# A change to a kernel

A Trainium2 kernel in raw Bass. Each change is traced through the code before it is run; then its result is given, and at the end why.

## The inputs

From the reference program:

~~~python
D_MODEL = 1024
BATCH = 1
SEQ = 256
DEPTH = 2
CHUNK = 64
N_MEM = 256
EPS = 1e-6
MASK_VALUE = -1e30
D_MIX = D_MODEL
HG_HEADS = 4
HG_DIM = D_MIX // 4 // HG_HEADS
D_A = HG_HEADS * HG_DIM
D_B = D_MIX // 4
CONV_W = 3
CONV_GROUPS = 4
D_C = D_MIX - D_A - D_B
MLA_HEADS = 8
MLA_V = D_C // MLA_HEADS
MLA_NOPE = 64
MLA_ROPE = 32
Q_LORA = D_MODEL // 4
KV_LORA = D_MODEL // 8
ROPE_THETA = 10000.0
Q_BLOCK = 128
SPLIT_SIZES = (D_A, D_A, D_A, D_A, D_B, D_B, D_B, Q_LORA, KV_LORA, MLA_ROPE)
D_IN = 4 * D_A + 3 * D_B + Q_LORA + KV_LORA + MLA_ROPE
XA_HEADS = 4
XA_DIM = D_MODEL // XA_HEADS
N_GROUPS = 4
EXPERTS_PER_GROUP = 8
N_EXPERTS = N_GROUPS * EXPERTS_PER_GROUP
TOP_K = 2
D_EXPERT = D_MODEL // 4
kernel_name = 'hybrid_chunk_causal_block'
~~~

The reference program's inputs, by name, type and shape:

~~~text
x: float32 [1, 256, 1024]
mem: float32 [1, 256, 1024]
positions: int32 [1, 256]
norm_mix: float32 [2, 1024]
w_in: float32 [2, 1024, 2208]
hgrn_lower_bounds: float32 [2, 256]
hgrn_norm: float32 [2, 64]
conv_w: float32 [2, 3, 256]
conv_norm: float32 [2, 256]
mla_q_norm: float32 [2, 256]
mla_w_uq: float32 [2, 256, 768]
mla_kv_norm: float32 [2, 128]
mla_w_ukv: float32 [2, 128, 1024]
mla_out_norm: float32 [2, 512]
w_out: float32 [2, 1024, 1024]
norm_cross: float32 [2, 1024]
norm_mem: float32 [2, 1024]
xa_wq: float32 [2, 1024, 1024]
xa_wk: float32 [2, 1024, 1024]
xa_wv: float32 [2, 1024, 1024]
xa_wo: float32 [2, 1024, 1024]
norm_ffn: float32 [2, 1024]
router_group_w: float32 [2, 1024, 4]
router_group_b: float32 [2, 4]
router_expert_w: float32 [2, 4, 1024, 8]
router_expert_b: float32 [2, 4, 8]
expert_w_gate: float32 [2, 32, 1024, 256]
expert_w_up: float32 [2, 32, 1024, 256]
expert_w_down: float32 [2, 32, 256, 1024]
final_norm: float32 [1024]
~~~

## The kernel

This version passes the check below. Parts that the changes do not touch are left out, as marked.

~~~python
from contextlib import ExitStack
import numpy as np
import concourse.bass as bass
from concourse import mybir
F32 = mybir.dt.float32
I32 = mybir.dt.int32
U8 = mybir.dt.uint8
U32 = mybir.dt.uint32
ALU = mybir.AluOpType
ACT = mybir.ActivationFunctionType
AX = mybir.AxisListType
P = 128
L = 2
S = 256
D = 1024
T = S // P
# ... lines 17 to 22 left out
MH, NOPE, ROPE, MV = 8, 64, 32, 64
# ... lines 24 to 26 left out
XH, XD = 4, 256
NG, EG = 4, 8
NE = NG * EG
# ... lines 30 to 32 left out
QUAD = 4
RING = 6
UNIT = 4096
LEVELS = 4
WARM_UP = 10
LEAST_BLOCK = 8
UNIT_DMAS = 1
LOADED = 16 * UNIT_DMAS
# ... lines 41 to 56 left out
def unit_width(n):
    name, w, n0, n1, rows = UNITS[n]
    chunks = {"uq": 2, "ukv": 1}.get(name, KC)
    return chunks * (n1 - n0)
UNIT_AT = [0]
for _n in range(len(UNITS)):
    UNIT_AT.append(UNIT_AT[-1] + P * unit_width(_n))
QUADS_PER_STEP = 1
UNITS_PER_QUAD = 6
STEP_UNITS = QUADS_PER_STEP * UNITS_PER_QUAD
DRAIN = 6
EARLY = 6
EARLY_QUAD = 1
EARLY_ORDER = ((2, 0, 1, 3, 4), (0, 1, 5, 3, 2, 4))
assert STEP_UNITS % RING == 0
MOE_STEPS = NE // QUAD // QUADS_PER_STEP
EXPERT_UNITS = NE // QUAD * UNITS_PER_QUAD
PARTED = [EXPERT_UNITS - 3, EXPERT_UNITS - 2, EXPERT_UNITS - 1]
QUADS = MOE_STEPS * QUADS_PER_STEP
# ... lines 76 to 89 left out
    for at, unit in enumerate(units_in_use_order(lay)):
# ... lines 91 to 132 left out
    before = RING_ORDER[n - RING][1] if RING <= n < len(RING_ORDER) else None
    return HALVED_BEHIND.index(before) if before in HALVED_BEHIND else None
# ... lines 135 to 150 left out
def shape_tables():
# ... lines 152 to 165 left out
    half = ROPE // 2
# ... lines 167 to 210 left out
def hybrid_trunk(nc, tables, level_masks, a, out):
    with ExitStack() as ctx:
        def sb(name, shape, dt=F32, stack=ctx):
            return stack.enter_context(nc.sbuf_tensor(name, shape, dt))
        def sem(name):
            return ctx.enter_context(nc.semaphore(name))
# ... lines 217 to 225 left out
        result = early[5][:, 0:T * D].rearrange("p (t d) -> p t d", t=T)
# ... lines 227 to 238 left out
        lb_tmp = sb("lb_tmp", [P, 4, 2])
        ss = sb("ss", [P, 5])
        ms = sb("ms", [P, 2])
        rs0 = sb("rs0", [P, 2])
        rs = sb("rs", [P, 2])
        nt = sb("nt", [P, 2])
        minus_half = sb("minus_half", [P, 2])
# ... lines 246 to 259 left out
        with ExitStack() as st:
# ... lines 261 to 268 left out
            gate = sb("gate", [P, 2, S], F32, st)
            small = sb("small", [P, 64], F32, st)
            with ExitStack() as s1:
# ... lines 272 to 277 left out
                ql = sb("ql", [P, 2, S], F32, s1)
# ... lines 279 to 291 left out
        with ExitStack() as st:
            sb("early_rest_experts", [P, EARLY_REST], F32, st)
            hn = sb("hn", [P, T, KC, P], F32, st)
# ... lines 295 to 305 left out
            later_place = sb("later_place", [P, T, NE], F32, st)
        behind_mixer = TABLES["blk64"][0]
        last_gain = [ropeT.rearrange("p a s -> p (a s)"), tab[:, behind_mixer:behind_mixer + D // 2]]
# ... lines 309 to 316 stand in the diff
                  "r_exp": 2, "r_exp_e": 2, "r_chosen": 2, "ffn_rstd": 2, "first_slots": 1,
                  "half_done": 2, "half_kept": 3}
        M = {n: sem(n) for n in counts}
        def in_layer(lay, name, n):
            return lay * counts[name] + n
        pe_job, act_emptied, dve_emptied = sem("pe_job"), sem("act_emptied"), sem("dve_emptied")
        of_experts = ["rounds", "sel_written", "comb_written", "m_gather", "m_up", "m_turn", "m_down", "m_scatter",
                      "xt_ready", "silu", "hid_ready", "turned", "ya_ready", "yv_ready"]
        EXPERTS = [{n: sem(f"{n}{lay}") for n in of_experts} for lay in range(L)]
        LATER_ROUNDS = [{n: sem(f"later_{n}{lay}") for n in [n for n in of_experts if n not in ("rounds", "m_scatter")] + ["places_moved"]} for lay in range(L)]
# ... lines 327 to 330 left out
        early_in = [sem(f"early_in{n}") for n in range(EARLY)]
        unit_free = sem("unit_free")
        early_free = sem("early_free")
        half_free = sem("half_free")
# ... lines 335 to 340 stand in the diff
        xT_in = sem("xT_in")
        tables_in = sem("tables_in")
        params_in = sem("params_in")
# ... lines 344 to 361 left out
        last_rstd = sem("last_rstd")
        first_scaled = sem("first_scaled")
        second_scaled = sem("second_scaled")
        stored = sem("stored")
# ... lines 366 to 369 left out
        def _(sp):
# ... lines 371 to 375 left out
            def load_early(lay, n):
                behind = len(EARLY_ORDER[lay]) - EARLY_ORDER[lay].index(n)
                dst, src = expert_unit(lay, (EARLY_QUAD + 1) * UNITS_PER_QUAD - behind, early[n])
                sp.dma_start(dst, src).then_inc(early_in[n], 16)
            def load_quarter_early(lay, n, quarter):
                behind = len(EARLY_ORDER[lay]) - EARLY_ORDER[lay].index(n)
                dst, src = expert_unit(lay, (EARLY_QUAD + 1) * UNITS_PER_QUAD - behind, early[n])
                x = slice(quarter * UNIT // 4, (quarter + 1) * UNIT // 4)
                sp.dma_start(dst[:, x], src[:, x]).then_inc(early_in[n], 16)
            def static_unit(base, n):
# ... lines 386 to 388 left out
                if before == "in_b" and of == 0:
                    k = UNIT_NUMBER[NEXT_AHEAD]
                    src = fixed_units[1:2, UNIT_AT[k]:UNIT_AT[k + 1]].rearrange("l (p x) -> p (l x)", p=P)
# ... lines 392 to 407 left out
                if halved(n) is not None:
                    sp.wait_ge(half_free, len(HALVED_BEHIND) * of + halved(n) + 1)
                    dst, src = expert_unit(lay, name, ring[slot])
                    sp.dma_start(dst[:, 0:UNIT // 2], src[:, 0:UNIT // 2]).then_inc(half_in[halved(n)], 16)
                    sp.wait_ge(unit_free, base + (n + 1))
                    sp.dma_start(dst[:, UNIT // 2:UNIT], src[:, UNIT // 2:UNIT]).then_inc(unit_in[slot], 16)
# ... lines 414 to 422 left out
                if isinstance(name, int):
                    dst, src = expert_unit(lay, name, ring[slot])
                else:
                    k = UNIT_NUMBER[name]
                    dst = ring[slot][:, 0:unit_width(k)]
                    src = fixed_units[lay:lay + 1, UNIT_AT[k]:UNIT_AT[k + 1]].rearrange("l (p x) -> p (l x)", p=P)
                sp.dma_start(dst, src).then_inc(unit_in[slot], 16)
            def load_again(lay, k):
                n = early_buffer(lay, k)
# ... lines 432 to 440 stand in the diff
                for unit in units_of_quads(lay, quads):
                    if PLACED[lay][unit] is None:
                        static_unit(base, RING_AT[unit])
                    elif unit[1] >= (EARLY_QUAD + 1) * UNITS_PER_QUAD:
                        load_again(lay, unit[1])
            def step_units(base, lay, j):
                for u in range(STEP_UNITS):
                    slot = (LATER_ROUNDS_AT[lay] + u) % RING
                    sp.wait_ge(unit_free, base + (LATER_ROUNDS_AT[lay] + u + 1))
                    dst, src = expert_unit(lay, j * STEP_UNITS + u, ring[slot])
                    sp.dma_start(dst, src).then_inc(unit_in[slot], 16)
            sp.wait_ge(unit_free, 1)
            first = fixed_units[0, UNIT_AT[0]:UNIT_AT[1]].rearrange("(p h x) -> p h x", p=P, h=2)
            for n in range(2):
                half = slice(n * KC // 2 * S, (n + 1) * KC // 2 * S)
                sp.dma_start(memN.rearrange("p c s -> p (c s)")[:, half], a["mem_turned"][:, half]).then_inc(memT_in[n], 16)
                sp.dma_start(ring[0][:, half], first[:, n]).then_inc(part_in[0] if n == 0 else unit_in[0], 16)
# ... lines 458 to 464 left out
            for lay in range(L):
# ... lines 466 to 473 left out
                sp.sem_inc(sp_took, 1)
# ... lines 475 to 478 left out
                            step_units(base_j, lay, j2)
                            sp.reg_add(issued, issued, STEP_UNITS)
# ... lines 481 to 491 stand in the diff
            ring_base = pe.alloc_register("ring_base")
            pe.reg_mov(ring_base, 0)
            pe.sem_inc(unit_free, RING)
# ... lines 495 to 498 left out
            def begin(name, of=None):
                of = lay if of is None else of
                n = INDEX[of, name]
                m = last_in_bank(n)
                if m is not None:
                    wait_emptied(JOBS[m][0], JOBS[m][1])
                return bank[JOBS[n][3]]
# ... lines 506 to 617 left out
            def up(E, q, base, units, free_before, part=range(4), first=False, parted=False):
                for n in part:
# ... lines 620 to 625 left out
                    for c in range(2):
# ... lines 627 to 633 left out
                        if n == 0 and c == 0 and free_before is not None:
                            pe.wait_ge(E["m_down"], q * 2)
                            pe.sem_inc(free_before, 1)
# ... lines 637 to 640 left out
            def turn(E, q, odd, free_up, behind_job=None):
# ... lines 642 to 644 left out
                pe.sem_inc(free_up, 1)
                of_hid, of_comb = bank[2][:, 256 - 256 * odd:512 - 256 * odd], bank[2][:, 256 * odd:256 * odd + 256]
                for c in range(2):
                    pe.transpose(of_hid[:, c * P:c * P + P], hid[:, c * P:c * P + P], ident)
                pe.wait_ge(E["comb_written"], q + 1)
                for t in range(T):
# ... lines 651 to 657 stand in the diff
                    number, buffer, loads = units[n]
                    if next_gathered:
                        pe.wait_ge(E["xt_ready"], (q + 1) * 2 + (n + 1))
                    w = down_view(unit_memory(base, number, buffer, loads))
                    for c in range(2):
                        for e in range(QUAD):
# ... lines 664 to 667 left out
                        if n == 1 and c == 0:
                            pe.wait_ge(E["m_down"], q * 2 + 1)
                            pe.sem_inc(freed(units[0][1]), 1)
                    mm.then_inc(E["m_down"], 1)
            def add_rows(E, q, odd, t, n):
                pe.wait_ge(E["ya_ready"] if n == 0 else E["yv_ready"], q + 1)
                mm = pe.matmul(sums(t, n)[:, :], turned[:, 4 * odd + t], yy[:, n * 512:n * 512 + 512],
                               start=False, stop=False, skip_group_check=True)
                if "m_scatter" in E:
                    mm.then_inc(E["m_scatter"], 1)
# ... lines 678 to 697 stand in the diff
                x = slice(j % 2 * S, j % 2 * S + S)
                pe.matmul(sums(t, j // 2)[:, x], turned[:, 4 * (q % 2) + t], yy[:, j * S:j * S + S],
                          start=False, stop=True, skip_group_check=True).then_inc(E["m_scatter"], 1)
            def add_last_quarters(E, j):
                for t in range(T):
                    add_last_quarter(E, j, t)
            def last_down_and_scatter(E, units):
                pe.wait_ge(E["turned"], QUADS)
# ... lines 706 to 709 left out
                add_last_quarters(E, 0)
                if lay < L - 1:
                    last_quarter(E, units, 2)
                    add_last_quarters(E, 1)
                    last_quarter(E, units, 3)
                    add_last_quarters(E, 2)
                    add_last_quarters(E, 3)
# ... lines 717 to 726 stand in the diff
            def spread_rstd(n, diagonals):
                pe.matmul(bank[7][:, n * S:(n + 1) * S], tb("ones"), diagonals, start=True, stop=True).then_inc(rows_turned, 1)
            lay = 0
# ... lines 730 to 732 left out
            o = begin("xk0")
            w = slot_view("xk0")
            for c in range(KC):
                if c % 2 == 0:
                    pe.wait_ge(mem_gained, c // 2 + 1)
                if c == 0:
                    pe.wait_ge(part_in[0], LOADED)
# ... lines 740 to 762 left out
            for lay in range(L):
# ... lines 764 to 926 left out
                for n in range(2):
                    o = begin(f"mo{n}")
                    for t in range(T):
                        for k in range(4):
                            hx = 4 * n + k
                            dst = o[64 * (k % 2):64 * (k % 2) + 64, (k // 2) * S + t * P:(k // 2) * S + (t + 1) * P]
# ... lines 933 to 1015 left out
                def router(o, t, n):
                    after(f"ffn_xt{2 * t + n}")
                    for c in range(4 * n, 4 * n + 4):
                        mm = pe.matmul(o[:, 0:NG + NE], fT[:, c, t * P:t * P + P], w_rout[:, c], start=(c == 0), stop=(c == KC - 1))
                    return mm
                def last_transposes():
                    for half, o in enumerate((begin("ffn_xt3"), opened("xout3"))):
                        if half == 0:
                            pe.wait_ge(M["half_kept"], in_layer(lay, "half_kept", 1))
                        else:
                            wait_emptied(lay, "xout3")
                        for c in (2 * half, 2 * half + 1):
                            mm = pe.transpose(o[:, c % 2 * P:c % 2 * P + P], h[:, 1, (4 + c) * P:(5 + c) * P], ident)
                        mm.then_inc(pe_job if half else M["half_done"], 1)
# ... lines 1030 to 1042 left out
                pe.wait_ge(M["params"], in_layer(lay, "params", 32))
                o = begin("router0")
                router(o, 0, 0)
# ... lines 1046 to 1057 stand in the diff
                pe.wait_ge(M["first_slots"], in_layer(lay, "first_slots", 1))
                wait_emptied(lay, "places0")
                gather_chunks(0, range(KC))
                o = begin("places1")
# ... lines 1062 to 1064 left out
                pe.wait_ge(M["normed"], in_layer(lay, "normed", 6))
# ... lines 1066 to 1149 left out
        def _(act):
            steps = [0]
            def tick():
                steps[0] += 1
                return 1
            def settle():
                act.wait_ge(M["act_step"], steps[0])
            def job(name, of=None):
                n = INDEX[lay if of is None else of, name]
                act.wait_ge(pe_job, n + 1)
                return bank[JOBS[n][3]]
# ... lines 1161 to 1172 left out
            def sum_squares(src, junk, t, ready=None):
                for n in range(2):
                    if ready:
                        act.wait_ge(dve_emptied, emptied(lay, f"{ready}{2 * t + n}"))
                    half = slice(n * D // 2, (n + 1) * D // 2)
                    act.activation(junk[:, half], src[:, t, half], ACT.Square, scale=D ** -0.5,
                                   accum_out=ss[:, 2 * t + n:2 * t + n + 1]).then_inc(M["sumsq"], 1)
            def sum_squares_by_halves(junk):
                for n in range(2):
                    half = slice(n * D // 2, (n + 1) * D // 2)
# ... lines 1183 to 1199 left out
            def keep_memory(of, name):
# ... lines 1201 to 1205 left out
                else:
                    o = job(name, 0)
                    for t in range(T):
                        act.activation(vv[:, t, S * n:S * n + S], o[:, t * S:(t + 1) * S], ACT.Copy,
                                       scale=mem_rs[:, t:t + 1]).then_inc(M["act_step"], tick())
# ... lines 1211 to 1236 left out
            for lay in range(L):
                E = EXPERTS[lay]
                row = slice(lay, lay + 1)
                act.dma_start(w_rout.rearrange("p c n -> p (c n)"), a["router_w"][row].rearrange("l p n -> p (l n)")).then_inc(M["params"], 16)
                act.dma_start(b_rout[:, :], a["router_b"][row].broadcast_to([P, NG + NE])).then_inc(M["params"], 16)
# ... lines 1242 to 1250 left out
                else:
                    for t in range(T):
                        act.wait_ge(M["normed"], in_layer(lay, "normed", t + 1))
                        for n in range(2):
                            act.activation(h[:, t, 512 * n:512 * n + 512], sums(t, n)[:, :], ACT.Copy).then_inc(h_back, 1)
# ... lines 1256 to 1262 stand in the diff
                def exp_level(lv):
                    act.wait_ge(M["diff"], in_layer(lay, "diff", lv + 1))
                    if lv == 0:
                        act.activation(flat(ql), flat(dl), ACT.Exp).then_inc(M["expdiff"], 1)
                        act.activation(flat(kl), flat(dl), ACT.Exp, scale=-1.0).then_inc(M["expdiff"], 1)
# ... lines 1268 to 1274 stand in the diff
                copy_out("c", flat(cu))
                exp_level(3)
                copy_out("cq", flat(lat[:, 0:2]))
                act.wait_ge(M["qk_state"], in_layer(lay, "qk_state", 1))
                act.wait_ge(pe_job, INDEX[lay, f"lv{LEVELS - 1}o"] + 1)
                act.activation(flat(ql), flat(bcum), ACT.Exp).then_inc(M["act_step"], tick())
                act.activation(flat(kl), flat(dl), ACT.Exp).then_inc(M["expdiff"], 1)
# ... lines 1282 to 1287 left out
                act.activation(rl[:, 0], o[:, 0:S], ACT.Ln, bias=tb("eps"), scale=1.0 / 256).then_inc(M["act_step"], tick())
                act.activation(rl[:, 1], o[:, S:2 * S], ACT.Ln, bias=tb("eps"), scale=1.0 / 128).then_inc(act_emptied, 1)
                settle()
                act.wait_ge(act_emptied, emptied(lay, "latss"))
                act.activation(flat(rl), flat(rl), ACT.Exp, scale=-0.5).then_inc(M["lat_rstd"], 1)
# ... lines 1293 to 1337 left out
                def exponentials(t):
                    for n in range(2 * t, 2 * t + 2):
                        act.wait_ge(M["x_max"], in_layer(lay, "x_max", n + 1))
                        o = job(f"xs{n}")
                        for k in range(2):
                            x = 2 * n + k
                            i = act.activation(pr[:, n // 2, 2 * (n % 2) + k], o[:, k * S:(k + 1) * S], ACT.Exp, bias=xsm[:, x:x + 1],
                                               scale=XD ** -0.5, accum_out=xsm[:, 8 + x:9 + x])
# ... lines 1346 to 1386 left out
                def keep_last_quarter(E, j):
                    act.wait_ge(E["m_down"], (QUADS - 1) * 2 + j + 1)
                    act.activation(yy[:, j * S:j * S + S], bank[j][:, 0:S], ACT.Copy).then_inc(E["ya_ready"], 1)
                def sum_squares_of_sums(E, t, n, x, added, into):
                    act.wait_ge(E["m_scatter"], 4 * (QUADS - 1) + added)
                    act.activation(hn[:, t, 4 * n:4 * n + 4].rearrange("p c k -> p (c k)")[:, x], sums(t, n)[:, x], ACT.Square, scale=D ** -0.5,
                                   accum_out=ss[:, into:into + 1]).then_inc(M["sumsq"], 1)
# ... lines 1394 to 1403 left out
                for q in range(QUADS):
# ... lines 1405 to 1408 left out
                    if q + 1 == QUADS:
# ... lines 1410 to 1413 left out
                        for t in range(T):
                            sum_squares_of_sums(E, t, 0, both, T + t + 1, 2 * t)
                        if lay < L - 1:
                            for t in range(T):
                                sum_squares_of_sums(E, t, 1, both, 3 * T + t + 1, 2 * t + 1)
                    else:
                        first_outputs(E, q)
                    if q + 1 == DRAIN:
# ... lines 1422 to 1440 stand in the diff
            def tick():
                steps[0] += 1
                return 1
            def settle():
                dve.wait_ge(M["dve_step"], steps[0])
            def st(i):
                i.then_inc(M["dve_step"], tick())
            def job(name):
                n = INDEX[lay, name]
                dve.wait_ge(pe_job, n + 1)
                return bank[JOBS[n][3]]
# ... lines 1452 to 1454 left out
            def mean_square(k, t):
                dve.wait_ge(M["sumsq"], in_layer(lay, "sumsq", 2 * (k + t + 1) if k else T + t + 1))
                dve.tensor_scalar(ms[:, t:t + 1], ss[:, 2 * t:2 * t + 1], ss[:, 2 * t + 1:2 * t + 2], EPS, ALU.add, ALU.add).then_inc(M["meansq"], 1)
                dve.wait_ge(M["meansq"], in_layer(lay, "meansq", k + t + 1))
                st(dve.tensor_scalar(minus_half[:, t:t + 1], ms[:, t:t + 1], -0.5, None, ALU.mult))
            def refine(k, t):
                col = slice(t, t + 1)
# ... lines 1462 to 1544 left out
            for lay in range(L):
# ... lines 1546 to 1564 left out
                else:
                    for t in range(T):
# ... lines 1567 to 1570 left out
                        i.then_inc(M["normed"], 1)
# ... lines 1572 to 1583 left out
                for ct in range(2):
                    st(dve.tensor_scalar(dl[:, ct], dl[:, ct], lb_tab[:, 1, lay, ct:ct + 1], lb_tab[:, 0, lay, ct:ct + 1], ALU.mult, ALU.add))
                settle()
# ... lines 1587 to 1593 stand in the diff
                for ct in range(2):
                    st(dve.tensor_tensor_scan(bcum[:, ct], tb("restart"), dl[:, ct], 0.0, ALU.mult, ALU.add))
                settle()
                def differences(lv):
# ... lines 1598 to 1602 left out
                    if lv == 0:
                        dve.tensor_tensor(d4, b4, r4, ALU.subtract).then_inc(M["diff"], 1)
                    else:
                        st(dve.tensor_tensor(d4, b4, r4, ALU.subtract))
                        settle()
                        dve.scalar_tensor_tensor(flat(dl), flat(dl), -1.0, flat(dl), ALU.mult, ALU.min).then_inc(M["diff"], 1)
                def scale_level(lv):
                    dve.wait_ge(M["expdiff"], in_layer(lay, "expdiff", lv + 2))
# ... lines 1611 to 1614 left out
                    dve.tensor_tensor(flat(kl), flat(kh), flat(dl if lv else kl), ALU.mult).then_inc(M["levels_ready"], 1)
                def keep_level(lv):
                    for odd in range(2):
                        o = job(f"lv{lv}{'eo'[odd]}")
# ... lines 1619 to 1621 left out
                differences(0)
                scale_level(0)
                for lv in range(1, LEVELS):
# ... lines 1625 to 1631 stand in the diff
                    scale_level(lv)
                    keep_level(lv - 1)
                    if lv == 3:
                        dve.wait_ge(act_emptied, emptied(lay, "c"))
                        gone(dve.tensor_tensor(flat(cu), flat(cu), job("hc")[:, :], ALU.mult))
                b4 = flat(bcum).rearrange("p (n k) -> p n k", k=CHUNK)
                dve.wait_ge(M["levels_ready"], in_layer(lay, "levels_ready", LEVELS))
# ... lines 1639 to 1641 left out
                dve.sem_inc(M["qk_state"], 1)
                keep_level(LEVELS - 1)
                dve.wait_ge(dve_emptied, emptied(lay, f"lv{LEVELS - 1}o"))
                dve.sem_inc(M["scores_done"], 1)
                dve.wait_ge(M["expdiff"], in_layer(lay, "expdiff", LEVELS + 2))
# ... lines 1647 to 1650 left out
                dve.sem_inc(M["ktok_scaled"], 1)
# ... lines 1652 to 1729 left out
                for t, mp in enumerate((mp0, mp1)):
                    keys = P * (t + 1)
                    per = 4 if t == 0 else 2
                    for n in range(2 if t == 0 else 4):
                        o = job(f"ms{n if t == 0 else 2 + n}")[:, :].rearrange("p (k s) -> p k s", k=per)
                        dst = mp[:, n * per:(n + 1) * per]
# ... lines 1736 to 1822 left out
                def first_slots(t, written):
                    o = job(f"places{t}")
                    dve.tensor_tensor(sel[:, t], o[:, 0:QUAD].unsqueeze(2).broadcast_to([P, QUAD, SLOTS]),
                                      tb("slots").unsqueeze(1).broadcast_to([P, QUAD, SLOTS]), ALU.is_equal).then_inc(written, 1)
                def keep_places(t):
                    gone(dve.tensor_copy(place[:, t], job(f"places{t}")[:, 0:NE]))
                def add_last_bank():
                    o = job("xout3")
                    for half in range(2):
                        x = slice(D // 2 + half * S, D // 2 + (half + 1) * S)
                        dve.tensor_tensor(h[:, 1, x], h[:, 1, x], o[:, half * S:(half + 1) * S], ALU.add).then_inc(dve_emptied if half else M["half_kept"], 1)
                def keep_last_transposes():
                    for half, of in enumerate(("ffn_xt3", "xout3")):
# ... lines 1836 to 1839 left out
                        c = slice(4 + 2 * half, 6 + 2 * half)
                        dve.tensor_tensor(fT[:, c, P:2 * P], bank[JOBS[INDEX[lay, of]][3]][:, 0:S].rearrange("p (c s) -> p c s", c=2),
                                          gains[:, 3, c].unsqueeze(2).broadcast_to([P, 2, P]), ALU.mult).then_inc(dve_emptied if half else M["half_kept"], 1)
                logits(0)
                keep_transposes("ffn", 3, 1, (0,))
                choose(0)
# ... lines 1846 to 1852 stand in the diff
                keep_last_transposes()
# ... lines 1854 to 1862 stand in the diff
                def slot_matrix(E, q, places, e):
                    dve.tensor_tensor(sel[:, :], places[:, :, e].unsqueeze(3).broadcast_to([P, T, QUAD, SLOTS]),
                                      tb("slots").unsqueeze(1).unsqueeze(1).broadcast_to([P, T, QUAD, SLOTS]),
# ... lines 1866 to 1872 left out
                def keep_inputs(E, q):
                    for half in range(2):
                        dve.wait_ge(E["m_gather"], q * 2 + (half + 1))
                        dve.tensor_tensor(xT[:, 4 * half:4 * half + 4], bank[half][:, :].rearrange("p (c s) -> p c s", c=4),
                                          gains[:, 3, 4 * half:4 * half + 4].unsqueeze(2).broadcast_to([P, 4, P]), ALU.mult).then_inc(E["xt_ready"], 1)
# ... lines 1878 to 1896 left out
                def keep_last_quarter(E, j):
                    dve.wait_ge(E["m_down"], (QUADS - 1) * 2 + j + 1)
                    dve.tensor_copy(yy[:, j * S:j * S + S], bank[j - 2][:, 0:S]).then_inc(E["yv_ready"], 1)
# ... lines 1900 to 1947 left out
                def count_rounds():
# ... lines 1949 to 1958 left out
                    dve.sem_inc(sp_rounds, 1)
                for q in range(QUADS):
# ... lines 1961 to 1970 left out
                    if q + 1 != QUADS:
                        second_outputs(E, q)
                    else:
                        keep_last_quarter(E, 2)
# ... lines 1975 to 1981 stand in the diff
                        later_rounds(LATER_ROUNDS[lay])
                        slot_matrix(E, DRAIN, place, experts(DRAIN))
                        weighted_slots(E, DRAIN, experts(DRAIN))
# ... lines 1985 to 2004 stand in the diff
            pool.wait_ge(rotary_ready, 1)
            pool.memset(ropeT[64:128, 1], 1.0).then_inc(rotary_ready, 1)
# ... lines 2007 to 2016 left out
            pool.sem_inc(angles, 1)
# ... lines 2018 to 2021 left out
def reduced_angles(engine, step, dst, positions, angle, turns, part_of, frequency, quarter, halfpi):
# ... lines 2023 to 2027 left out
    src = angle
    for part in (6.28125, 0.0019340515136718750, 2 * np.pi - 6.28125 - 0.0019340515136718750):
        step(engine.tensor_scalar(part_of, turns, -float(part), None, ALU.mult))
        step(engine.tensor_tensor(dst, part_of, src, ALU.add))
        src = dst
# ... lines 2033 to 2036 left out
def pack_params(a):
    def chunks(x, n):
# ... lines 2039 to 2050 left out
def pack_fixed_units(a):
    half = ROPE // 2
# ... lines 2053 to 2064 left out
    for n, (name, w, n0, n1, rows) in enumerate(UNITS):
# ... lines 2066 to 2069 left out
        else:
            x = x.reshape(L, rows_in // P, P, n1 - n0).transpose(0, 2, 1, 3)
        out[:, UNIT_AT[n]:UNIT_AT[n + 1]] = x.reshape(L, -1)
    return out
def pack_expert_units(a):
    nq = NE // QUAD
    out = np.empty((L, nq, UNITS_PER_QUAD, P, UNIT), np.float32)
# ... lines 2077 to 2083 stand in the diff
_PACKED = ["w_in", "mla_w_uq", "mla_w_ukv", "w_out", "xa_wq", "xa_wk", "xa_wv", "xa_wo",
           "expert_w_gate", "expert_w_up", "expert_w_down"]
def kernel(**inputs):
# ... lines 2087 to 2110 left out
~~~

## The check

Each version is built for the chip and then run in the instruction-level simulator with its race detector on. The run must end, and the outputs must be finite and agree with the reference within bounds. A version can fail by a data race, a semaphore race, a deadlock, NaN or inf, wrong values, a read of memory that it has not written, or a refusal by the build. The simulator fills memory that was never written with NaN and refuses most reads of bytes that still belong to an earlier tile.

## Change 1, to the kernel above

~~~diff
--- before.py
+++ after.py
@@ -309,8 +309,8 @@
         bank = [ctx.enter_context(nc.psum_tensor(f"bank{n}", [P, 512], F32)) for n in range(8)]
         def sums(t, n):
             return bank[4 + 2 * t + n]
-        counts = {"params": 32, "act_step": 0, "dve_step": 0, "sumsq": 13, "meansq": 6, "rstd0": 6, "normed": 6, "sig_q": 1,
-                  "sig_g": 1, "fgate": 1, "logf": 1, "diff": LEVELS, "expdiff": LEVELS + 2, "levels_ready": LEVELS, "qk_state": 1, "ktok_scaled": 1,
+        counts = {"params": 32, "act_step": 0, "dve_step": 0, "sumsq": 13, "meansq": 6, "rstd0": 6, "normed": 6, "sigmoids": 2,
+                  "fgate": 1, "logf": 1, "diff": LEVELS, "expdiff": LEVELS + 2, "levels_ready": LEVELS, "qk_state": 1, "ktok_scaled": 1,
                   "state_ready": 1, "scores_done": 1, "o_sum": 1, "hg_sq": 1, "hg_rstd": 1, "conv_yb": 1, "conv_sq": 1,
                   "conv_rstd": 1, "lat_sq": 1, "lat_rstd": 1, "lat_ready": 1, "kp_turned": 1, "mixed": 3, "mla_k": 1, "mla_q": 1,
                   "mla_neg": 2, "mla_exp": 16, "mla_p": 2, "mla_osq": 2, "mla_rstd": 2, "x_max": 4, "x_exp": 8, "x_p": 2,
@@ -335,6 +335,7 @@
         half_in = [sem(f"half_in{n}") for n in range(len(HALVED_BEHIND))]
         ahead_in = sem("ahead_in")
         memT_in = [sem(f"memT_in{n}") for n in range(2)]
+        last_part_in = sem("last_part_in")
         part_in = [sem(f"part_in{n}") for n in range(len(PARTED))]
         mem_in = sem("mem_in")
         x_in = sem("x_in")
@@ -432,9 +433,14 @@
                 sp.wait_ge(early_free, early_freed_by(lay, k))
                 dst, src = expert_unit(lay, k, early[n])
                 if k in PARTED:
-                    for half in range(2):
-                        x = slice(half * UNIT // 2, (half + 1) * UNIT // 2)
-                        sp.dma_start(dst[:, x], src[:, x]).then_inc(part_in[PARTED.index(k)] if half else early_in[n], 16)
+                    whole = k < EXPERT_UNITS - 1
+                    x = slice(0, UNIT // 2)
+                    sp.dma_start(dst[:, x], src[:, x]).then_inc(early_in[n], 16)
+                    x = slice(UNIT // 2, UNIT if whole else 3 * UNIT // 4)
+                    sp.dma_start(dst[:, x], src[:, x]).then_inc(part_in[PARTED.index(k)], 16)
+                    if not whole:
+                        x = slice(3 * UNIT // 4, UNIT)
+                        sp.dma_start(dst[:, x], src[:, x]).then_inc(last_part_in, 16)
                 else:
                     sp.dma_start(dst, src).then_inc(early_in[n], 16)
             def quads_units(base, lay, quads):
@@ -481,11 +487,11 @@
             base = sp.snap(issued)
             quads_units(base, L - 1, range(DRAIN, QUADS))
             rows_out = out.rearrange("b (t p) d -> p (b t) d", p=P)
+            sp.wait_ge(first_scaled, 1)
+            sp.dma_start(rows_out[:, 0, 0:D // 2], result[:, 0, 0:D // 2]).then_inc(stored, 16)
             for t in range(T):
                 sp.wait_ge(second_scaled, t + 1)
                 sp.dma_start(rows_out[:, t, D // 2:D], result[:, t, D // 2:D]).then_inc(stored, 16)
-                sp.wait_ge(first_scaled, t + 1)
-                sp.dma_start(rows_out[:, t, 0:D // 2], result[:, t, 0:D // 2]).then_inc(stored, 16)
             sp.wait_ge(stored, 16 * 2 * T)
         @block.tensor
         def _(pe):
@@ -651,7 +657,7 @@
                     mm = pe.transpose(of_comb[:, t * P:t * P + P], comb[:, t].rearrange("p e s -> p (e s)"), ident)
                 mm.then_inc(E["m_turn"], 1)
             def down_view(unit):
-                return unit.rearrange("p (h e c x) -> p e c h x", h=2, e=QUAD, c=2)
+                return unit.rearrange("p (h c e x) -> p e c h x", h=2, e=QUAD, c=2)
             def down(E, q, base, units, behind_job=None, next_gathered=False):
                 pe.wait_ge(E["turned"], q + 1)
                 for n in range(2):
@@ -678,20 +684,23 @@
             def scatter(E, q, odd, t):
                 for n in range(2):
                     add_rows(E, q, odd, t, n)
-            def last_quarter(E, units, j):
+            def last_quarter(E, units, j, chunks=range(2)):
                 q = QUADS - 1
                 number, buffer, loads = units[j // 2]
                 w = down_view(unit_memory(None, number, buffer, loads))
-                if j % 2:
+                if j % 2 and 0 in chunks:
                     pe.wait_ge(part_in[1 + j // 2], LOADED * (lay + 1))
-                for c in range(2):
+                for c in chunks:
+                    if j == 3 and c == 1:
+                        pe.wait_ge(last_part_in, LOADED * (lay + 1))
                     for e in range(QUAD):
                         mm = pe.matmul(bank[j % 2][32 * e:32 * e + 32, 0:S], turned[:, 2 + c, 32 * e:32 * e + 32], w[:, e, c, j % 2],
                                        start=(c == 0), stop=(c == 1), tile_position=(0, 32 * e))
                     if j == 2 and c == 0:
                         pe.wait_ge(E["m_down"], q * 2 + 2)
                         pe.sem_inc(freed(units[0][1]), 1)
-                mm.then_inc(E["m_down"], 1)
+                if 1 in chunks:
+                    mm.then_inc(E["m_down"], 1)
             def add_last_quarter(E, j, t):
                 q = QUADS - 1
                 pe.wait_ge(E["ya_ready"] if j < 2 else E["yv_ready"], q + j % 2 + 1)
@@ -717,10 +726,10 @@
                 else:
                     last_quarter(E, units, 2)
                     add_last_quarters(E, 1)
-                    last_quarter(E, units, 3)
-                    for t in range(T):
-                        for j in (2, 3):
-                            add_last_quarter(E, j, t)
+                    last_quarter(E, units, 3, (0,))
+                    add_last_quarters(E, 2)
+                    last_quarter(E, units, 3, (1,))
+                    add_last_quarters(E, 3)
             def keep_busy(into, n):
                 for _ in range(n):
                     pe.matmul(bank[into][:, 0:P], ident, tb("before"), start=True, stop=True)
@@ -1046,12 +1055,12 @@
                 router(o, 0, 1).then_inc(pe_job, 1)
                 raw_transposes(1, 0)
                 to_rows("xout", oT, base, 1, 1, range(3, KC))
+                r1 = begin("router1")
+                router(r1, 1, 0)
                 free_unit("xout3")
+                last_transposes()
                 pe.wait_ge(M["r_chosen"], in_layer(lay, "r_chosen", 1))
                 pe.matmul(begin("places0")[:, 0:NE], tb("before"), chosen[:, 0], start=True, stop=True).then_inc(pe_job, 1)
-                last_transposes()
-                r1 = begin("router1")
-                router(r1, 1, 0)
                 last_of_router(r1)
                 keep_busy(2, 3)
                 pe.wait_ge(M["normed"], in_layer(lay, "normed", 5))
@@ -1256,7 +1265,7 @@
                 for name in FIRST_KEYS_VALUES[4:] if lay == 0 else NEXT_BEHIND_LAYER:
                     keep_memory(lay, name)
                 act.activation(flat(dl), job("f")[:, :], ACT.Exp, scale=-1.0).then_inc(act_emptied, 1)
-                act.activation(flat(ql), job("q")[:, :], ACT.Exp, scale=-1.0).then_inc(M["sig_q"], 1)
+                act.activation(flat(ql), job("q")[:, :], ACT.Exp, scale=-1.0).then_inc(M["sigmoids"], 1)
                 copy_out("i", ih.rearrange("p t s -> p (t s)"))
                 act.wait_ge(M["fgate"], in_layer(lay, "fgate", 1))
                 act.activation(flat(dl), flat(dl), ACT.Ln).then_inc(M["logf"], 1)
@@ -1268,7 +1277,7 @@
                     else:
                         act.activation(flat(dl), flat(dl), ACT.Exp).then_inc(M["expdiff"], 1)
                 exp_level(0)
-                act.activation(flat(gate), job("g")[:, :], ACT.Exp, scale=-1.0).then_inc(M["sig_g"], 1)
+                act.activation(flat(gate), job("g")[:, :], ACT.Exp, scale=-1.0).then_inc(M["sigmoids"], 1)
                 exp_level(1)
                 copy_out("b", flat(cb))
                 exp_level(2)
@@ -1422,19 +1431,17 @@
                         if lay == 0:
                             keep_memory(1, NEXT_IN_QUAD[q])
                         later_rounds(LATER_ROUNDS[lay])
-            def last_tile_rstd(t):
-                if t == 0:
-                    act.wait_ge(M["meansq"], in_layer(L, "meansq", 1))
-                act.wait_ge(M["sumsq"], in_layer(L, "sumsq", T + t + 1))
-                act.activation(nt[:, t:t + 1], ss[:, 2 * t + 1:2 * t + 2], ACT.Ln, bias=ms[:, t:t + 1]).then_inc(M["act_step"], tick())
-                settle()
-                act.activation(rs0[:, t:t + 1], nt[:, t:t + 1], ACT.Exp, scale=-0.5).then_inc(M["rstd0"], 1)
+            sum_squares_of_sums(EXPERTS[L - 1], 0, 1, slice(0, S), 2 * T + 1, 4)
+            sum_squares_of_sums(EXPERTS[L - 1], 0, 1, slice(S, 2 * S), 3 * T + 1, 1)
+            act.wait_ge(M["meansq"], in_layer(L, "meansq", 2))
+            act.activation(nt[:, :], ms[:, :], ACT.Ln).then_inc(M["act_step"], tick())
+            settle()
+            act.activation(rs0[:, :], nt[:, :], ACT.Exp, scale=-0.5).then_inc(M["rstd0"], 1)
+            act.wait_ge(last_rstd, 1)
             for t in range(T):
-                sum_squares_of_sums(EXPERTS[L - 1], t, 1, slice(0, 2 * S), 2 * T + 2 * t + 2, 2 * t + 1)
-                last_tile_rstd(t)
-            for t in range(T):
-                act.wait_ge(last_rstd, t + 1)
                 act.activation(result[:, t, 0:D // 2], result[:, t, 0:D // 2], ACT.Copy, scale=rs[:, t:t + 1]).then_inc(first_scaled, 1)
+            act.wait_ge(first_scaled, T)
+            act.dma_start(out.rearrange("b (t p) d -> p (b t) d", p=P)[:, 1, 0:D // 2], result[:, 1, 0:D // 2]).then_inc(stored, 16)
         @block.vector
         def _(dve):
             steps = [0]
@@ -1587,7 +1594,7 @@
                 st(dve.tensor_scalar(flat(dl), flat(dl), 1e-6, 1.0, ALU.max, ALU.min))
                 settle()
                 dve.tensor_scalar(flat(kh), flat(dl), -1.0, 1.0, ALU.mult, ALU.add).then_inc(M["fgate"], 1)
-                dve.wait_ge(M["sig_q"], in_layer(lay, "sig_q", 1))
+                dve.wait_ge(M["sigmoids"], in_layer(lay, "sigmoids", 1))
                 inverse_of_one_more(flat(ql))
                 gone(dve.tensor_tensor(flat(qh), flat(ql), job("q")[:, :], ALU.mult))
                 dve.wait_ge(M["logf"], in_layer(lay, "logf", 1))
@@ -1625,7 +1632,7 @@
                     dve.wait_ge(M["levels_ready"], in_layer(lay, "levels_ready", lv))
                     differences(lv)
                     if lv == 1:
-                        dve.wait_ge(M["sig_g"], in_layer(lay, "sig_g", 1))
+                        dve.wait_ge(M["sigmoids"], in_layer(lay, "sigmoids", 2))
                         inverse_of_one_more(flat(gate))
                         gone(dve.tensor_tensor(flat(gate), flat(gate), job("g")[:, :], ALU.mult))
                         dve.wait_ge(dve_emptied, emptied(lay, "g"))
@@ -1846,7 +1853,6 @@
                 dve.wait_ge(M["sumsq"], in_layer(lay, "sumsq", 11))
                 st(dve.tensor_scalar(minus_half[:, 1:2], ss[:, 2:3], EPS, None, ALU.add))
                 add_last_bank()
-                first_slots(0, M["first_slots"])
                 settle()
                 dve.wait_ge(M["sumsq"], in_layer(lay, "sumsq", 12))
                 dve.tensor_tensor(ms[:, 1:2], minus_half[:, 1:2], ss[:, 4:5], ALU.add).then_inc(M["meansq"], 1)
@@ -1854,9 +1860,10 @@
                 dve.wait_ge(M["meansq"], in_layer(lay, "meansq", 6))
                 dve.wait_ge(M["sumsq"], in_layer(lay, "sumsq", 13))
                 st(dve.tensor_scalar(minus_half[:, 1:2], ss[:, 3:4], ms[:, 1:2], -0.5, ALU.add, ALU.mult))
-                keep_places(0)
                 refine(4, 1)
                 dve.sem_inc(M["ffn_rstd"], 1)
+                first_slots(0, M["first_slots"])
+                keep_places(0)
                 logits(1)
                 choose(1)
                 ne = QUADS_PER_STEP * QUAD
@@ -1975,7 +1982,7 @@
                         if lay == L - 1:
                             dve.wait_ge(last_gain_in, 32)
                             for t in range(T):
-                                dve.wait_ge(M["sumsq"], in_layer(L, "sumsq", t + 1))
+                                dve.wait_ge(E["m_scatter"], 4 * (QUADS - 1) + T + t + 1)
                                 st(dve.tensor_tensor(result[:, t, 0:D // 2], sums(t, 0)[:, :], last_gain[0], ALU.mult))
                         keep_last_quarter(E, 3)
                     if q + 1 == DRAIN:
@@ -1985,20 +1992,33 @@
                         keep_inputs(E, DRAIN)
                         dve.wait_ge(E["comb_written"], DRAIN + 1)
                         slot_matrix(E, DRAIN + 1, place, experts(DRAIN + 1))
+            def squares_of_second_tile(x, added, into):
+                dve.wait_ge(E["m_scatter"], 4 * (QUADS - 1) + added)
+                st(dve.tensor_tensor_reduce(hn[:, 1, 4:8].rearrange("p c k -> p (c k)")[:, x], sums(1, 1)[:, x], sums(1, 1)[:, x],
+                                            1.0 / D, 0.0, ALU.mult, ALU.add, into))
+            dve.wait_ge(M["sumsq"], in_layer(L, "sumsq", 2))
             dve.tensor_scalar(ms[:, :], ss[:, 0:4:2], EPS, None, ALU.add).then_inc(M["meansq"], 1)
+            third = lb_tmp[:, 0, 1:2]
+            squares_of_second_tile(slice(0, S), 2 * T + 2, third)
+            squares_of_second_tile(slice(S, 2 * S), 3 * T + 2, ss[:, 3:4])
             dve.wait_ge(M["meansq"], in_layer(L, "meansq", 1))
+            settle()
+            st(dve.tensor_scalar(ms[:, 1:2], ss[:, 3:4], ms[:, 1:2], third, ALU.add, ALU.add))
+            dve.wait_ge(M["sumsq"], in_layer(L, "sumsq", 4))
+            st(dve.tensor_scalar(ms[:, 0:1], ss[:, 1:2], ms[:, 0:1], ss[:, 4:5], ALU.add, ALU.add))
+            settle()
+            dve.sem_inc(M["meansq"], 1)
+            st(dve.tensor_scalar(minus_half[:, :], ms[:, :], -0.5, None, ALU.mult))
+            dve.wait_ge(M["rstd0"], in_layer(L, "rstd0", 1))
+            settle()
+            st(dve.tensor_tensor(nt[:, :], rs0[:, :], minus_half[:, :], ALU.mult))
+            settle()
+            st(dve.tensor_tensor(nt[:, :], nt[:, :], rs0[:, :], ALU.mult))
+            settle()
+            dve.scalar_tensor_tensor(rs[:, :], nt[:, :], 1.5, rs0[:, :], ALU.add, ALU.mult).then_inc(last_rstd, 1)
+            dve.wait_ge(last_rstd, 1)
             for t in range(T):
-                col = slice(t, t + 1)
-                dve.wait_ge(M["sumsq"], in_layer(L, "sumsq", T + t + 1))
-                st(dve.tensor_scalar(minus_half[:, col], ss[:, 2 * t + 1:2 * t + 2], ms[:, col], -0.5, ALU.add, ALU.mult))
-                dve.wait_ge(M["rstd0"], in_layer(L, "rstd0", t + 1))
-                settle()
-                st(dve.tensor_scalar(nt[:, col], rs0[:, col], rs0[:, col], minus_half[:, col], ALU.mult, ALU.mult))
-                settle()
-                st(dve.scalar_tensor_tensor(rs[:, col], nt[:, col], 1.5, rs0[:, col], ALU.add, ALU.mult))
-                settle()
-                dve.sem_inc(last_rstd, 1)
-                dve.scalar_tensor_tensor(result[:, t, D // 2:D], sums(t, 1)[:, :], rs[:, col], last_gain[1], ALU.mult, ALU.mult).then_inc(second_scaled, 1)
+                dve.scalar_tensor_tensor(result[:, t, D // 2:D], sums(t, 1)[:, :], rs[:, t:t + 1], last_gain[1], ALU.mult, ALU.mult).then_inc(second_scaled, 1)
         @block.gpsimd
         def _(pool):
             pool.memset(ropeT[0:64, 0], 1.0).then_inc(rotary_ready, 1)
@@ -2077,7 +2097,7 @@
     for k, name in enumerate(("expert_w_gate", "expert_w_up")):
         x = a[name].reshape(L, nq, QUAD, 4, 2, P, FE).transpose(0, 1, 3, 5, 4, 2, 6)
         out.reshape(L, nq, UNITS_PER_QUAD, P, 2, 2, QUAD, FE)[:, :, 0:4, :, :, k] = x
-    x = a["expert_w_down"].reshape(L, nq, QUAD, 2, P, 2, 2, S).transpose(0, 1, 5, 4, 6, 2, 3, 7)
+    x = a["expert_w_down"].reshape(L, nq, QUAD, 2, P, 2, 2, S).transpose(0, 1, 5, 4, 6, 3, 2, 7)
     out[:, :, 4:6] = x.reshape(L, nq, 2, P, UNIT)
     return out.reshape(L * EXPERT_UNITS, P, UNIT)
 _INS = ["x", "mem", "positions", "final_norm"]
~~~

### Trace

1. Hunks in order.
- `counts`: `sig_q`, `sig_g` become `sigmoids` (2 per layer).
- New semaphore `last_part_in`.
- `load_again`: unit 47's second half arrives as two quarters.
- SP stores: row tile 0's first half moves ahead of the loop; tile 1's first half moves to ACT's queue.
- `down_view`: `(h e c x)` becomes `(h c e x)`.
- `last_quarter`: gains `chunks`. The last layer's `last_quarter(3)` splits around `add_last_quarters(E, 2)` (banks 1, 5, 7).
- PE router order: `router1`, `last_transposes`, then `places0`.
- ACT sigmoid increments renamed.
- ACT tail: squares of `sums(0, 1)` by halves, a joint rstd, a DMA.
- DVE sigmoid waits renamed; `first_slots(0)` and `keep_places(0)` moved later.
- DVE product into `result` waits on `m_scatter`, not `sumsq`.
- DVE tail: `tensor_tensor_reduce` over `sums(1, 1)`, then a joint rstd.
- Host packing transposed.

2. Can `sigmoids` >= 1 be met by the gate's increment? ACT increments for `q`, then runs `exp_level(0)`, which waits for `diff` 1. DVE makes that after passing its first sigmoid wait. Per layer the values are 1 and 2, then 3 and 4. The two increments are separated, so the merge is sound.

3. Do the quarters match the layout? Unit 47 has h=1, c=0 at columns 2048:3072 and c=1 at 3072:4096, from 2*2*4*256 = 4096. `part_in[2]` covers the first and `last_part_in` the second. The waits are 16 and 32 over two layers. The host axes are L, nq, e, c, p, n, h, s; the new transpose gives L, nq, n, p, h, c, e, s, which matches the view. Unit 46 keeps its whole half for j=1.

4. Does the split accumulation survive? `last_quarter(E, units, 3, (0,))` starts four quadrants of bank 1. The intervening adds write banks 5 and 7 only. Chunk 1 then accumulates and increments `m_down`. Bank 1 was emptied before: `add_last_quarters(E, 1)` waited for ACT's copy through `ya_ready`. The adds for j=2 need `yv_ready` q+1, made by DVE's `keep_last_quarter(E, 2)`, which does not depend on j=3. DVE's next waits on `m_scatter` are for +3 and +4, made by the j=1 adds. No cycle appears.

5. Router order: `pe_job` is now incremented by the transposes before `places0`. The JOBS table is left out. DVE consumes the transposes before `first_slots(0)`, so whichever index is larger, both results exist by the time it reads places if the counter waits are positional. Bank assignments of `router1` and `places0` are also left out, so nothing is concluded about sharing. `first_slots` still follows `choose(0)` and precedes `logits(1)`.

6. Tail counts. `sumsq` for L: +1, +2 from the n=0 squares, then +3, +4. DVE waits 2 and 4. `meansq`: +1 from the `ms` op, +2 by `sem_inc` after `settle()`; ACT waits 2. `rstd0` +1 and `last_rstd` 1 agree. `stored`: three SP stores and one ACT store give 64 = 16*2*T. `ss[:, 3:4]` was last read in layer 1, by DVE and by ACT, before the tail, and `lb_tmp[:, 0, 1:2]` exists in [P, 4, 2]. Every small read has a settle or a semaphore in front. The arithmetic is mean square plus EPS, then y0*(1.5 - 0.5*m*y0*y0), as before.

7. Which m_scatter values belong to which banks? The last quad makes j=0: +1, +2; j=1: +3, +4; j=2: +5 (bank 5), +6 (bank 7); j=3: +7 (bank 5), +8 (bank 7). ACT reads `sums(0, 1)[:, 0:S]` after 2*T+1 = 5 and the other half after 7. DVE reads `sums(1, 1)` after 6 and 8. The data itself is final in each half when read.

8. What keeps PE out of bank 5 during ACT's first read? After +5 PE adds into bank 7, finishes j=3 in bank 1, then waits only `yv_ready` q+2 and writes bank 5, columns S:2S. That semaphore comes from DVE's `keep_last_quarter(E, 3)`, which waits for `m_down` alone. No ACT increment is involved. So the ACT read of bank 5 and the PE write of bank 5 are unordered. The Trainium skill's PSUM page says that a collision is by bank and quadrant, disjoint columns included.

9. The same on bank 7. DVE's `keep_last_quarter(E, 3)` precedes `squares_of_second_tile(slice(0, S), 6, third)` in DVE's order, so PE is already released for its j=3 adds when DVE reads the first half. Nothing makes PE's write at +8 wait for that read. The old order added j=2 and j=3 for one t together and waited 6 and 8, so no write to that bank remained; that protection is gone.

10. The product into `result`: ACT squares `sums(t, 0)` after m_scatter T+t+1, and DVE now reads banks 4 and 6 on the same value. The removed `dve.wait_ge(M["sumsq"], in_layer(L, "sumsq", t + 1))` had put DVE behind ACT's read. Two readers on one bank also collide by that PSUM page. For t=0 and t=1 no other line orders them. DVE's `yv_ready` work at j=2 depends on PE, not on ACT's squares.

11. Operand legality of `tensor_tensor_reduce(..., sums(1, 1)[:, x], sums(1, 1)[:, x], ...)`: both tensor inputs are in PSUM. The Trainium skill says VectorE may take one such input, and that the chip reads the second as zeros without an error. On the chip tile 1's second-half squares would be lost. The printed lines do not show whether the builder refuses this; a refusal would precede the race, while the stated behaviour is silent.

12. The stores: SP's first store waits `first_scaled` 1, made by ACT for t=0; ACT's DMA waits for 2. Both read finished bytes.

13. Weighing: the semaphore merge, packing and counts hold. The unordered accesses to banks 4 to 7 exist on every schedule as missing order, and are expected to be reported as PSUM bank conflicts. The double PSUM operand is second, as a refusal or wrong values. The forecast is a data race.

Verdict before the run: it fails with a data race (chance of passing: 27 in 100).

### Result

The version was refused by the build.

~~~text
AssertionError: custom_op TENSOR_TENSOR_REDUCE: in0 and in1 are both PSUM; copy one to SBUF first
  line 2128, in kernel: hybrid_trunk(nc, aps.pop("tables"), aps.pop("level_masks"), aps, out)
  line 1445, in hybrid_trunk: @block.vector
  line 2002, in _: squares_of_second_tile(slice(0, S), 2 * T + 2, third)
  line 1997, in squares_of_second_tile: st(dve.tensor_tensor_reduce(hn[:, 1, 4:8].rearrange("p c k -> p (c k)")[:, x], sums(1, 1)[:, x], sums(1, 1)[:, x],
~~~

## Trying a fix

Step 11 found it: line 1997 passes `sums(1, 1)[:, x]` as in0 and in1, and line 2002 makes the first call. A repair needs SBUF inputs. Steps 8 to 10 show bank overlaps hidden behind the refusal, so those reads must be ordered too.

~~~diff
--- before.py
+++ after.py
@@ -1432,5 +1432,5 @@
                             keep_memory(1, NEXT_IN_QUAD[q])
                         later_rounds(LATER_ROUNDS[lay])
-            sum_squares_of_sums(EXPERTS[L - 1], 0, 1, slice(0, S), 2 * T + 1, 4)
+            sum_squares_of_sums(EXPERTS[L - 1], 0, 1, slice(0, S), 3 * T + 1, 4)
             sum_squares_of_sums(EXPERTS[L - 1], 0, 1, slice(S, 2 * S), 3 * T + 1, 1)
             act.wait_ge(M["meansq"], in_layer(L, "meansq", 2))
@@ -1983,5 +1983,5 @@
                             dve.wait_ge(last_gain_in, 32)
                             for t in range(T):
-                                dve.wait_ge(E["m_scatter"], 4 * (QUADS - 1) + T + t + 1)
+                                dve.wait_ge(M["sumsq"], in_layer(L, "sumsq", t + 1))
                                 st(dve.tensor_tensor(result[:, t, 0:D // 2], sums(t, 0)[:, :], last_gain[0], ALU.mult))
                         keep_last_quarter(E, 3)
@@ -1995,10 +1995,12 @@
             def squares_of_second_tile(x, added, into):
                 dve.wait_ge(E["m_scatter"], 4 * (QUADS - 1) + added)
-                st(dve.tensor_tensor_reduce(hn[:, 1, 4:8].rearrange("p c k -> p (c k)")[:, x], sums(1, 1)[:, x], sums(1, 1)[:, x],
-                                            1.0 / D, 0.0, ALU.mult, ALU.add, into))
+                copied = hn[:, 1, 4:8].rearrange("p c k -> p (c k)")[:, x]
+                st(dve.tensor_copy(copied, sums(1, 1)[:, x]))
+                settle()
+                st(dve.tensor_tensor_reduce(copied, copied, copied, 1.0 / D, 0.0, ALU.mult, ALU.add, into))
             dve.wait_ge(M["sumsq"], in_layer(L, "sumsq", 2))
             dve.tensor_scalar(ms[:, :], ss[:, 0:4:2], EPS, None, ALU.add).then_inc(M["meansq"], 1)
             third = lb_tmp[:, 0, 1:2]
-            squares_of_second_tile(slice(0, S), 2 * T + 2, third)
+            squares_of_second_tile(slice(0, S), 3 * T + 2, third)
             squares_of_second_tile(slice(S, 2 * S), 3 * T + 2, ss[:, 3:4])
             dve.wait_ge(M["meansq"], in_layer(L, "meansq", 1))
~~~

The copy is the only PSUM read in the helper, and `settle()` orders it before the reduction, whose inputs are then in SBUF. The counts 3*T+1 and 3*T+2 leave no PE write to banks 5 and 7; the `sumsq` wait puts DVE behind ACT on banks 4 and 6. Open risks are the in-place custom reduction, its argument meaning, and the reordered `router1` and `places0`, whose banks are left out. A pass is somewhat likelier than not. Chance of passing: 62 in 100.

The patched version passed the check.

The run confirms that the build accepts the in-place reduction and that the outputs agree; it was not run on a chip. The patch cures the refusal. "A repair needs SBUF inputs" asks too much: one SBUF input is enough. No run tested the later counts or the `sumsq` wait alone, or reported a bank conflict. They give up squaring the first halves before the last adds, and the change's `m_scatter` wait.

## Why change 1 failed

`sums(1, 1)` is `bank[7]`, made with `nc.psum_tensor`. The PSUM page of the Trainium skill allows a VectorE instruction at most one tensor input from PSUM, and the builder enforces it as the instruction is built, so semaphores and order play no part. Before the change these squares were an ACT `Square` activation, which has one tensor input.

On a chip. The build refuses this version, so no program exists and nothing reaches a chip.

The trace in hindsight. Step 11 found the operands and the skill's limit, then left the result open: "The printed lines do not show whether the builder refuses this; a refusal would precede the race". Step 13 then ranked the race first. Nothing supported the assumption that the build would let the call through. The printed `bank` list and `sums` already show a broken engine rule in an instruction built before anything is simulated, and the check lists such a refusal as a failure. A certain breach should have been ranked above a race that needs a run.

The unordered accesses of steps 8 to 10 follow from the printed lines, but no run had them in a program that the build accepted, so whether the check would report them stays open. The patched version removes them. ACT waits for `3 * T + 1` and DVE for `3 * T + 2`, counted after the earlier quads: 7 for bank 5 and 8 for bank 7, the last add into each. The restored `sumsq` wait puts DVE's product behind ACT's squares in banks 4 and 6. The counts in steps 6 and 7 hold on recount.

To carry over. For any VectorE instruction with two tensor inputs, such as one that takes over an ACT `Square`, check the memory of both: the same PSUM tensor passed twice is still two PSUM inputs. Rank a certain breach of an operand rule ahead of a race that only a run can show, because the build, which comes first, may refuse it.
